# A change to a kernel

A Trainium2 kernel in raw Bass. Each change is traced through the code before it is run; then its result is given, and at the end why.

## The inputs

From the reference program:

~~~python
D_MODEL = 1024
BATCH = 1
SEQ = 256
DEPTH = 1
N_META = 16
BLOCK = 128
LEAD_PAD = BLOCK - N_META
SB_HEAD_DIM = 64
SB_WIDTH = D_MODEL // 2
SB_HEADS = SB_WIDTH // SB_HEAD_DIM
HG_HEAD_DIM = 128
HG_WIDTH = D_MODEL - SB_WIDTH
HG_HEADS = HG_WIDTH // HG_HEAD_DIM
MIX_WIDTH = SB_WIDTH + HG_WIDTH
IN_SPLITS = [SB_WIDTH, SB_WIDTH, SB_WIDTH, HG_WIDTH, HG_WIDTH, HG_WIDTH, HG_WIDTH]
IN_PROJ_WIDTH = sum(IN_SPLITS)
N_GROUPS = 4
EXPERTS_PER_GROUP = 8
N_EXPERTS = N_GROUPS * EXPERTS_PER_GROUP
TOP_K_IN_GROUP = 2
EXPERT_FF = D_MODEL // 2
MOE_BLOCK = 128
EPS = 1e-6
DEPTH_2 = 2
N_MEM = 256
HEAD_DIM = 64
MAIN_W = 3 * D_MODEL // 4
N_HEADS = MAIN_W // HEAD_DIM
MEM_HEADS = 4
MEM_W = D_MODEL - MAIN_W
MEM_HEAD_DIM = MEM_W // MEM_HEADS
MIX_W = MAIN_W + MEM_W
NSA_KV_HEADS = 1
NSA_KV_W = NSA_KV_HEADS * HEAD_DIM
CMP_LEN = 32
CMP_STRIDE = 16
CMP_HIDDEN = 4 * HEAD_DIM
SLC_BLOCK = 64
SLC_TOPK = 16
WINDOW = 512
NSA_Q_CHUNK = 64
FORCE_SCORE = 1.0e4
MOBA_BLOCK = 256
def setup_inputs(seed=0):
    out = dict(first_inputs(seed))
    for name, value in second_inputs(seed + 1).items():
        if name != "x":
            out[name + "_2"] = value
    return out
def setup_inputs(seed=0):
    import zlib
    import numpy as np
    out = dict(_drawn_inputs(seed))
    spreads = {}
    factors = {'hg_gain': 3.282,
     'g_ffn': 2.777,
     'b_router_group': 7.214,
     'b_router_expert': 6.059,
     'g_final': 2.701,
     'a_cmp_pe_k_2': 8.0,
     'a_cmp_w1_k_2': 3.085,
     'a_cmp_w2_k_2': 3.262,
     'a_cmp_pe_v_2': 6.098,
     'a_w_mem_kv_2': 2.828,
     'b_w_mem_kv_2': 2.88,
     'ffn_conv_b_2': 8.0}
    for name, (base, spread) in spreads.items():
        noise = np.random.default_rng([zlib.crc32(name.encode()), seed]).standard_normal(out[name].shape)
        drawn = base * np.exp(spread * noise) if base else spread * noise
        out[name] = jnp.asarray(drawn.astype(out[name].dtype))
    for name, factor in factors.items():
        out[name] = (out[name] * factor).astype(out[name].dtype)
    return out
~~~

## The kernel

This version passes the check below. Parts that the changes do not touch are left out, as marked.

~~~python
from contextlib import ExitStack
import concourse.bass as bass
import numpy as np
from concourse import mybir
F32 = mybir.dt.float32
BF16 = mybir.dt.bfloat16
U8 = mybir.dt.uint8
U32 = mybir.dt.uint32
I32 = mybir.dt.int32
ALU = mybir.AluOpType
ACT = mybir.ActivationFunctionType
AX = mybir.AxisListType
P = 128
T = 256
TB = T // P
D = 1024
KT = D // P
# ... lines 18 to 20 left out
RING = 6
HALF = 512
SB_HEADS, SB_D = 8, 64
HG_HEADS = 4
GROUPS, PER_GROUP = 4, 8
EXPERTS = GROUPS * PER_GROUP
FF_E = 512
HEADS, HD = 12, 64
PAIRS = HEADS // 2
MEM = 256
MEM_PAIRS = 2
SCALE = HD ** -0.5
CMP_LEN, CMP_STRIDE, CMP_HID = 32, 16, 256
N_CMP = (T - CMP_LEN) // CMP_STRIDE + 1
CMP_PAD = 16
BUCKETS, MAX_DIST = 32, 128
D_FF = 2816
FFT = D_FF // P
STEPS_F = FFT // 2
SLOTS = 64
PASSES = T // SLOTS
ALPHA = 4.0 ** 0.25
EPS, LN_EPS = 1e-6, 1e-5
# ... lines 44 to 49 stand in the diff
DIST_FWD = 512
FWD_ZERO = (CMP_PAD - 1) * CMP_STRIDE + CMP_LEN - 1
PACK = {"g_mix": (0, 8), "g_ffn": (8, 8), "lb": (16, 8), "sb_gain": (24, 4), "hg_gain": (28, 4),
        "pe_k": (32, 16), "pe_v": (48, 16), "conv_b": (64, 44), "g_final": (108, 8)}
PACK_ROWS = 116
CONV_ROWS = 3 * FFT
LAYER_PACK = {"ln1_g": (CONV_ROWS, 8), "ln1_b": (CONV_ROWS + 8, 8), "ln2_g": (CONV_ROWS + 16, 8), "ln2_b": (CONV_ROWS + 24, 8)}
LAYER_ROWS = CONV_ROWS + 32
def bucket_table():
    def rows(dist):
        n = np.maximum(dist, 0)
        half = BUCKETS // 2
        nf = np.maximum(n, 1).astype(np.float32)
        large = half + (np.log(nf / half) / np.float32(np.log(MAX_DIST / half)) * (BUCKETS - half)).astype(np.int32)
        bucket = np.where(n < half, n, np.minimum(large, BUCKETS - 1))
        out = np.zeros((BUCKETS + 1, len(dist)), np.float32)
        out[bucket, np.arange(len(dist))] = dist >= 0
        out[BUCKETS] = dist < 0
        return out
    return np.concatenate([rows(T - 1 - np.arange(DIST_REV)), rows(np.arange(DIST_FWD) - FWD_ZERO)], 1)
def ring_units():
    order = [("mem_kv_a", 0), ("mem_kv_b", 0)]
    order += [("w_in", c) for c in (4, 3, 5, 6, 0, 1, 2)]
# ... lines 73 to 86 left out
class Jobs:
    def __init__(self, banks):
        self.jobs, self.at, self.banks = [], {}, banks
    def add(self, name, engine, n):
        self.at[name] = len(self.jobs)
        self.jobs += [engine] * n
    def add_part(self, name, i, engine):
        self.at[name, i] = len(self.jobs)
        self.jobs.append(engine)
    def number(self, name, i=0):
        return self.at[name, i] if (name, i) in self.at else self.at[name] + i
    def bank(self, name, i=0):
# ... lines 99 to 102 left out
def first_block_order():
    return [("hgg", 0), ("kmT", 0), ("s0", 0), ("hgg", 1), ("k1T", 0), ("s1", 0),
            ("sbq", 0), ("level", 0), ("sbq", 1), ("level", 1), ("sbk", 0), ("level", 2), ("sbk", 1), ("level", 3),
            ("sbk", 2), ("level", 4), ("sbk", 3), ("level", 5), ("sbv", 0), ("level", 6), ("sbv", 1), ("level", 7),
            ("sbv", 2)]
def plan_jobs():
    j = Jobs(4)
    j.add("memT", "A", 4)
    j.add("mem_a", "A", 2)
    j.add("mem_b", "A", 2)
    j.add("pack", "A", 1)
    j.add("dist", "A", 2)
    j.add("aT", "V", KT)
    j.add("hgf", "A", 4)
    j.add("hgq", "A", 2)
    j.add("hgi", "A", 3)
    for what, i in first_block_order():
        if what in ("kmT", "s0", "k1T", "s1"):
            j.add(what, "V" if what == "s1" else "A", 1)
        elif what == "level":
            j.add(f"level{i}", "V", 2)
        else:
            j.add_part(what, i, "A")
    for i in range(16 + 2):
        if i < 16:
# ... lines 128 to 134 stand in the diff
    j.add("router", "V", 1)
    j.add("pos", "V", 1)
    j.add("cbT", "V", 1)
    j.add("xTa", "A", 3)
    j.add("xTa_last", "V", 1)
    j.add("a_q", "A", 3)
    j.add("a_kv", "A", 2)
    j.add("a_v", "A", 1)
    j.add("cmp_h", "A", 1)
    j.add("cmp_hT", "A", 2)
    j.add("cmp_kv", "A", 1)
    j.add("cmp_l", "V", 2)
    j.add("a_qm", "A", 1)
    j.add("cmp_pT", "A", 2)
    j.add("a_out", "V", 4)
    j.add("xTf0", "A", 3)
    j.add("xTf0_last", "V", 1)
    j.add("xTb", "A", 3)
    j.add("xTb_last", "V", 1)
    j.add("b_k", "A", 3)
    j.add("b_v", "A", 4)
    j.add("b_q", "A", 3)
    j.add("b_qm", "A", 1)
    j.add("b_out", "V", 4)
    j.add("xTf1", "A", 3)
    j.add("xTf1_last", "V", 1)
# ... lines 161 to 173 left out
def build(nc, x, meta_tokens, lb_logits, g_mix, w_in, sb_gain, hg_gain, w_out, g_ffn, w_router_group,
# ... lines 175 to 183 left out
    with ExitStack() as ctx:
        def sb(name, shape, dt=F32):
            return ctx.enter_context(nc.sbuf_tensor(name, shape, dt))
        def sem(name):
            return ctx.enter_context(nc.semaphore(name))
        bank = [ctx.enter_context(nc.psum_tensor(f"bank{i}", [P, HALF], F32)) for i in range(8)]
        ring = sb("ring", [P, RING, UNIT])
        X = sb("X", [P, TB, D])
        R = sb("R", [P, TB, D])
        XT = sb("XT", [P, KT, S1])
        rowvec = sb("rowvec", [P, 2, D])
# ... lines 195 to 198 left out
        zeros = sb("zeros", [P, HALF], BF16)
# ... lines 200 to 223 left out
        logf = take(4 * S1, 4, S1)
# ... lines 225 to 229 left out
        lev = [take(4 * T, 4, T) for _ in range(2)]
        at_score = used[0]
        score = take(8 * P, 8, P)
        at_hgi = used[0]
        hgi = take(3 * HALF, 3, HALF)
        hgg = take(2 * HALF, 2, HALF)
        S0 = take(HALF)
        S1t = take(HALF)
# ... lines 238 to 241 left out
        meta = arena[0:META, at_beta:at_beta + D]
        pack = view(at_score, 3 * P, 3, P)
        junk = view(at_lev, D)
        zm = [view(at_lev + 4 * T + i * S1, S1) for i in range(2)]
        rflat = R[:, :, :].rearrange("p a b -> p (a b)")
# ... lines 247 to 250 left out
        sbv = vflat[:, 0:3 * HALF].rearrange("p (a b) -> p a b", b=HALF)
        kT_rows = vflat[:, 3 * HALF:4 * HALF]
# ... lines 253 to 268 left out
        turned_sb = [take(HALF) for _ in range(2)]
        hidden_T = [v[:, 0:256] for v in turned_sb]
        give = [v[:, 256:HALF] for v in turned_sb]
        gated = take(TB * 4 * SLOTS, TB, 4 * SLOTS)
        yrow = [take(HALF) for _ in range(2)]
# ... lines 274 to 291 left out
        mixT = XT[:, :, 0:T]
        memT = XT[:, :, 0:MEM]
# ... lines 294 to 303 left out
        job_done = sem("job_done")
        emptied_a, emptied_v = sem("emptied_a"), sem("emptied_v")
# ... lines 306 to 308 left out
        stat_ready = sem("stat_ready")
        lbound_ready = sem("lbound_ready")
        hg_sig, hg_f, hg_log, hg_q = sem("hg_sig"), sem("hg_f"), sem("hg_log"), sem("hg_q")
        hg_arg, hg_exp, hg_fac = sem("hg_arg"), sem("hg_exp"), sem("hg_fac")
        z_ready, sig_ready, w_ready, wT_ready, sb_out = (sem("z_ready"), sem("sig_ready"), sem("w_ready"),
                                                        sem("wT_ready"), sem("sb_out"))
        wT_used = sem("wT_used")
# ... lines 316 to 349 left out
        def to_fill(pe, name, i=0):
            n = jobs.number(name, i)
            if n >= jobs.banks:
                engine, count = jobs.emptied(n - jobs.banks)
                pe.wait_ge(emptied[engine], count)
            return bank[n % jobs.banks]
        def filled(engine, name, i=0):
            n = jobs.number(name, i)
            engine.wait_ge(job_done, n + 1)
            return bank[n % jobs.banks]
        def wait_emptied(engine, name, i=0):
            who, count = jobs.emptied(jobs.number(name, i))
            engine.wait_ge(emptied[who], count)
# ... lines 363 to 368 left out
            def step(instruction):
                count[0] += 1
                instruction.then_inc(semaphore, 1)
                engine.wait_ge(semaphore, count[0])
# ... lines 373 to 386 left out
        def sm(at, n):
            return small[:, at:at + n]
# ... lines 389 to 394 left out
        def _(sp):
# ... lines 396 to 425 left out
            def wait_read(n):
                what, c = units[n]
                if (what, c) in last_job:
                    sp.wait_ge(job_done, jobs.number(*last_job[what, c]) + 1)
# ... lines 430 to 435 left out
            def load(n):
# ... lines 437 to 445 left out
                elif what[:-1] == "ffn_out":
                    rows = slice(c * 4 * P, min((c + 1) * 4 * P, D_FF))
# ... lines 448 to 457 left out
            sp.dma_start(R[:, :, :], mem_2[0].rearrange("(b p) d -> p b d", p=P)).then_inc(in_mem, 16)
            load(0)
            sp.dma_start(X[:, :, :], x[0].rearrange("(b p) d -> p b d", p=P)).then_inc(in_x, 16)
# ... lines 461 to 492 left out
            with sp.Fori(1, EXPERTS // 2) as i:
                for u in range(6):
                    n = base + u
                    w = (w_expert_gate, w_expert_up, w_expert_down)[u % 3]
                    rows = w.shape[2]
                    src = w[0].rearrange("e k n -> (e k) n")[bass.ds(i * (2 * rows) + (u // 3) * rows, rows), :]
# ... lines 499 to 503 left out
            with sp.If(more > 0):
                for k in ("gate", "up", "down"):
                    sp.wait_ge(moe[k], EXPERTS)
                with sp.Fori(0, more) as p:
                    with sp.Fori(0, EXPERTS // 2) as i:
                        sp.wait_ge(ov["done"], p * EXPERTS + i * 2 + 1)
                        for u in range(6):
                            w = (w_expert_gate, w_expert_up, w_expert_down)[u % 3]
                            rows = w.shape[2]
                            src = kmaj(w[0].rearrange("e k n -> (e k) n")[bass.ds(i * (2 * rows) + (u // 3) * rows, rows), :])
# ... lines 514 to 517 left out
            for tb in range(TB):
                sp.wait_ge(ln_done, 8 + tb)
                sp.dma_start(out[0, tb * P:(tb + 1) * P, :], X[:, tb, :]).then_inc(stored, 16)
            sp.wait_ge(stored, 16 * TB)
        @block.tensor
        def _(pe):
            def transposes(name, i, pairs):
                out_bank = to_fill(pe, name, i)
                for (rows, at, n), src in pairs:
                    last = pe.transpose(out_bank[0:rows, at:at + n], src, ident[0:n, 0:n])
                last.then_inc(job_done, 1)
            def product(dst, pairs):
                for k, (lhsT, rhs) in enumerate(pairs):
                    last = pe.matmul(dst, lhsT, rhs, start=k == 0, stop=k == len(pairs) - 1)
                return last
            def to_cols(name, rows, tiles=KT):
                for j in range(tiles // 2):
                    transposes(name, j, [((P, r * T + tb * P, P), rows[:, tb, (2 * j + r) * P:(2 * j + r + 1) * P])
                                         for r in range(2) for tb in range(TB)])
            def normed_to_cols(name, before):
                for tb in range(TB):
                    pe.wait_ge(normed, before + tb + 1)
                    for j in range(2):
                        transposes(*((name + "_last", 0) if (tb, j) == (1, 1) else (name, 2 * tb + j)), [((P, r * P, P), X[:, tb, (4 * j + r) * P:(4 * j + r + 1) * P]) for r in range(4)])
# ... lines 542 to 546 left out
            to_cols("memT", R)
            wait_emptied(pe, "memT", 3)
            for key, name in (("mem_kv_a", "mem_a"), ("mem_kv_b", "mem_b")):
                w = wait_weights(pe, (key, 0)).rearrange("p (k n) -> p k n", n=HALF)
                b = to_fill(pe, name, 0)
                for m in range(2):
                    last = product(b[:, m * MEM:(m + 1) * MEM], [(w[:, k, m * P:(m + 1) * P], memT[:, k, :]) for k in range(KT)])
                last.then_inc(job_done, 1)
                b = to_fill(pe, name, 1)
                for m in range(2):
                    last = product(b[:, m * MEM:(m + 1) * MEM], [(memT[:, k, m * P:(m + 1) * P], w[:, k, MEM:2 * MEM]) for k in range(KT)])
                last.then_inc(job_done, 1)
# ... lines 559 to 564 left out
            for i, (at, n) in enumerate(((0, DIST_REV), (DIST_REV, DIST_FWD))):
                b = to_fill(pe, "dist", i)
                pe.matmul(b[0:HEADS, 0:n], dist_rel, dist_sb[:, at:at + n], start=True, stop=True).then_inc(job_done, 1)
            pe.wait_ge(rows_ready, 1)
            wait_emptied(pe, "mem_b", 1)
            for k in range(KT):
                cut = slice(k * P, (k + 1) * P)
                transposes("aT", k, [((P, 0, META), meta[:, cut])] + [((P, META + tb * P, P), R[:, tb, cut]) for tb in range(TB)])
            for k in range(KT):
                wait_emptied(pe, "aT", k)
            def w_in_unit(c):
                return wait_weights(pe, ("w_in", c)).rearrange("p (k n) -> p k n", n=HALF)
            def cols_job(name, i, c, wide):
                w = w_in_unit(c)
                b = to_fill(pe, name, i)
                for r in range(1 if wide else 2):
                    m, n, src = (i, S1, slice(0, S1)) if wide else (2 * i + r, T, slice(META, S1))
                    last = product(b[:, r * T:r * T + n], [(w[:, k, m * P:(m + 1) * P], XT[:, k, src]) for k in range(KT)])
                last.then_inc(job_done, 1)
            def rows_job(name, i, c):
                w = w_in_unit(c)
                b = to_fill(pe, name, i)
                at, n = ((META, P), (META + P, P), (0, META))[i]
                product(b[0:n, :], [(XT[:, k, at:at + n], w[:, k, :]) for k in range(KT)]).then_inc(job_done, 1)
# ... lines 589 to 592 left out
            for i in range(3):
                rows_job("hgi", i, 5)
            def meta_keys():
                pe.wait_ge(hg_fac, 1)
                b = to_fill(pe, "kmT")
                for h in range(HG_HEADS):
                    last = pe.transpose(b[0:META, h * P:(h + 1) * P], fmeta[:, h, :], ident[:, :])
                last.then_inc(job_done, 1)
            def meta_state():
                b = to_fill(pe, "s0")
                wait_emptied(pe, "kmT")
                for h in range(HG_HEADS):
                    cut = slice(h * P, (h + 1) * P)
                    last = pe.matmul(b[:, cut], kT_rows[0:META, cut], hgi[0:META, 2, cut], start=True, stop=True)
                last.then_inc(job_done, 1)
            def block_keys():
                pe.wait_ge(hg_fac, 2)
                b = to_fill(pe, "k1T")
                for h in range(HG_HEADS):
                    last = pe.transpose(b[:, h * P:(h + 1) * P], lev[1][:, h, 0:P], ident[:, :])
                last.then_inc(job_done, 1)
            def block_state():
                b = to_fill(pe, "s1")
                wait_emptied(pe, "k1T")
                for h in range(HG_HEADS):
                    cut = slice(h * P, (h + 1) * P)
                    last = pe.matmul(b[:, cut], kT_rows[:, cut], hgi[:, 0, cut], start=True, stop=True)
                last.then_inc(job_done, 1)
            def level_products(level):
                if level < 7:
                    pe.wait_ge(hg_fac, level + 3)
                for i in range(2):
                    b = to_fill(pe, f"level{level}", i)
                    for c in range(4):
                        h, tb = (4 * i + c) // 2, c % 2
                        cut = slice(tb * P, (tb + 1) * P)
                        if level < 7:
                            left = right = lev[level % 2][:, h, cut]
                        else:
                            left, right = hgk[:, h, META + tb * P:META + (tb + 1) * P], hgq[:, h, cut]
                        last = pe.matmul(b[:, c * P:(c + 1) * P], left, right, start=True, stop=True)
                    last.then_inc(job_done, 1)
            for what, i in first_block_order():
# ... lines 636 to 649 left out
                elif what == "hgg":
                    rows_job("hgg", i, 6)
                elif what == "sbv":
                    rows_job("sbv", i, 2)
            def sb_unit(i):
                tb, h = divmod(i, SB_HEADS)
                return tb, h, META + (tb + 1) * P, slice(SB_D * (h % 2), SB_D * (h % 2) + SB_D)
            def sb_scores(i):
                tb, h, w, half = sb_unit(i)
                b = to_fill(pe, f"z{i}")
                pe.matmul(b[:, 0:w], sbq[half, h // 2, tb * P:(tb + 1) * P], sbk[half, h // 2, 0:w],
                          start=True, stop=True).then_inc(job_done, 1)
            def sb_transpose(i):
                tb, h, w, half = sb_unit(i)
                pe.wait_ge(w_ready, i + 1)
                src = beta[i % 2]
                b = to_fill(pe, f"wT{i}")
                last = pe.transpose(b[0:META, 0:P], src[:, 0:META], ident[:, :])
                for k in range(tb + 1):
                    last = pe.transpose(b[:, (k + 1) * P:(k + 2) * P], src[:, META + k * P:META + (k + 1) * P], ident[:, :])
                last.then_inc(job_done, 1)
            def sb_values(i):
                tb, h, w, half = sb_unit(i)
                wait_emptied(pe, f"wT{i}")
                dst = bank[4 + tb][:, h * SB_D:(h + 1) * SB_D]
                cut = slice(h * SB_D, (h + 1) * SB_D)
# ... lines 676 to 681 stand in the diff
                if 2 <= i < 18:
# ... lines 683 to 697 stand in the diff
                for tb in range(TB):
                    for n, key in enumerate(keys):
                        w = wait_weights(pe, key).rearrange("p (k n) -> p k n", n=HALF)
                        b = to_fill(pe, name, 2 * tb + n)
                        product(b[:, :], [(lhs[:, k, tb * P:(tb + 1) * P], w[:, k, :]) for k in range(KT)]).then_inc(job_done, 1)
            wait_emptied(pe, "mT", 3)
            rows_from("w_out", [("w_out", 0), ("w_out", 1)], mixT)
            pe.wait_ge(rows_ready, 3)
            to_cols("x2T", R)
            wait_emptied(pe, "x2T", 3)
            pe.wait_ge(in_small, 16 * 6)
            b = to_fill(pe, "router")
            for tb in range(TB):
                last = product(b[:, tb * 64:tb * 64 + 36], [(XT[:, k, tb * P:(tb + 1) * P], w_router[:, k, :]) for k in range(KT)])
            last.then_inc(job_done, 1)
            pe.wait_ge(gate_ready, 1)
            b = to_fill(pe, "pos")
            sel = [sm(650 + EXPERTS * tb, EXPERTS) for tb in range(TB)]
            everyone = ones[:, 0:P]
            product(b[:, 0:EXPERTS], [(tri[:, :], sel[0])])
            product(b[:, EXPERTS:2 * EXPERTS], [(everyone, sel[0]), (tri[:, :], sel[1])])
            product(b[:, 2 * EXPERTS:3 * EXPERTS], [(everyone, sel[0]), (everyone, sel[1])]).then_inc(job_done, 1)
            pe.wait_ge(tables_in, 16 * 3)
            b = to_fill(pe, "cbT")
# ... lines 722 to 725 left out
            last.then_inc(job_done, 1)
            for name in ("router", "pos", "cbT"):
                wait_emptied(pe, name)
            def clear_y():
                for y in range(4):
                    pe.matmul(bank[4 + y][:, :], zeros[:, 0:P], zeros[:, :], start=True, stop=False)
            def down(hidden, w, first_block=None):
                for tb in range(TB):
                    for n in range(2):
                        for q in range(2):
                            last = pe.matmul(bank[4 + 2 * tb + n][:, :], hidden[:, q, tb * P:(tb + 1) * P],
                                             w[:, q, n * HALF:(n + 1) * HALF], start=False, stop=first_block is not None and q == 1)
# ... lines 738 to 740 left out
            def up(bank_at, tiles):
                for ab, weights_of in enumerate(tiles):
                    last = product(bank[bank_at][:, ab * T:(ab + 1) * T],
                                   [(weights_of(k), XT[:, k, 0:T]) for k in range(KT)])
                return last
            base = first_unit["moe"]
            def gather(i):
                for k in range(KT):
                    dst = bank[2 + k // 4][:, (k % 4) * P:(k % 4 + 1) * P]
                    last = product(dst, [(R[:, tb, k * P:(k + 1) * P], pair_pick(tb, i)) for tb in range(TB)])
                return last
            def halves(e, at, w):
                for k in range(KT):
                    for j in range(2):
                        last = pe.matmul(bank[e % 2][64 * j:64 * j + 64, at:at + 256], xg_tile(e % 2, k),
                                         w[:, k, 256 * j:256 * j + 256], start=k == 0, stop=k == KT - 1)
                return last
            def turn(e):
                for q in range(2):
                    pe.transpose(bank[e % 2][:, q * P:(q + 1) * P], hid[e % 2][:, q * P:(q + 1) * P], ident[:, :])
                for tb in range(TB):
                    last = pe.transpose(bank[e % 2][:, 256 + tb * P:256 + (tb + 1) * P], gated[:, tb, e % 2 * P:(e % 2 + 1) * P], ident[:, :])
                return last
            def outputs(e, w):
                for f in range(4):
                    j, q = divmod(f, 2)
                    lhsT = hidden_T[e % 2][:, q * P + 64 * j:q * P + 64 * j + 64]
                    for n in range(2):
                        last = pe.matmul(bank[e % 2][64 * n:64 * n + 64, :], lhsT, w[:, f, n * HALF:(n + 1) * HALF],
                                         start=f == 0, stop=f == 3)
                return last
            def combine(e, start=False):
                for tb in range(TB):
                    for n in range(2):
                        half = slice(64 * n, 64 * n + 64)
                        last = pe.matmul(bank[4 + 2 * tb + n][:, :], give[e % 2][half, tb * P:(tb + 1) * P], yrow[e % 2][half, :],
                                         start=start, stop=False)
                return last
            def weights_of(e, which):
                n = base + 3 * e + which
                return ring[:, n % RING, :].rearrange("p (k n) -> p k n", n=D if which == 2 else HALF)
# ... lines 782 to 859 left out
            for y in range(4):
                last = pe.matmul(bank[4 + y][:, :], zeros[:, 0:P], zeros[:, :], start=False, stop=True)
            last.then_inc(sums_ready, 1)
            attention = [0]
            def attend(layer):
                mine = [u for u, key in enumerate(att) if key[0] == layer]
                def scores(u):
# ... lines 867 to 870 left out
                    for seg in range(2):
                        r = h % 2 if kind == "nsa" else seg
                        half = slice(64 * r, 64 * r + 64)
# ... lines 874 to 877 left out
                        dst = bank[u % 4][:, seg * w:(seg + 1) * w] if kind == "nsa" else bank[2 * (u % 2) + seg][:, 0:w]
# ... lines 879 to 939 left out
            def tiles(name, job, w_of_tiles):
# ... lines 941 to 943 left out
                last.then_inc(job_done, 1)
# ... lines 945 to 948 left out
            twice(b, T, a_cols(832, 64)).then_inc(job_done, 1)
            b = to_fill(pe, "a_kv", 1)
            twice(b, 0, a_cols(896, 64))
            twice(b, T, a_cols(1024, 64)).then_inc(job_done, 1)
# ... lines 953 to 955 left out
            last.then_inc(job_done, 1)
# ... lines 957 to 963 left out
            last.then_inc(job_done, 1)
            wait_emptied(pe, "cmp_h")
            for kv in range(2):
                b = to_fill(pe, "cmp_hT", kv)
                rows = slice(32 * kv, 32 * kv + N_CMP)
                for m in range(2):
                    last = pe.transpose(b[:, m * CMP_PAD:m * CMP_PAD + N_CMP], hrow[rows, m * P:(m + 1) * P], ident[rows, rows])
                last.then_inc(job_done, 1)
# ... lines 972 to 978 left out
            last.then_inc(job_done, 1)
            wait_emptied(pe, "cmp_kv")
            for tb in range(TB):
# ... lines 982 to 985 left out
                last.then_inc(job_done, 1)
            tiles("a_qm", 0, [a_cols(1188 + r * P, P) for r in range(2)])
            pe.wait_ge(cmp_x, 2)
            for j, n in enumerate((2, 1)):
# ... lines 990 to 994 left out
                last.then_inc(job_done, 1)
# ... lines 996 to 1033 left out
            wk = [wait_weights(pe, ("kv", c)).rearrange("p (k n) -> p k n", n=HALF) for c in range(3)]
# ... lines 1035 to 1038 left out
            for i, (tb, at, n) in enumerate([(tb, at, n) for at, n in ((768, 256), (1024, 512)) for tb in range(TB)]):
                b = to_fill(pe, "b_v", i)
                product(b[:, 0:n], [(XT[:, k, tb * P:(tb + 1) * P], kv_cols(at, n)(k)) for k in range(KT)]).then_inc(job_done, 1)
            wq = [wait_weights(pe, ("b_in", c)).rearrange("p (k n) -> p k n", n=HALF) for c in range(2)]
# ... lines 1043 to 1056 left out
        def _(act):
# ... lines 1058 to 1070 left out
            act.wait_ge(stat_ready, 1)
# ... lines 1072 to 1089 left out
            act.activation(logf[:, :, :], logf[:, :, :], ACT.Ln).then_inc(hg_log, 1)
# ... lines 1091 to 1118 left out
            def sb_sigmoids(i):
                w = META + (i // SB_HEADS + 1) * P
                wait_emptied(act, f"z{i}")
                if i >= 2:
                    act.wait_ge(w_ready, i - 1)
                    act.wait_ge(job_done, jobs.number(f"wT{i - 2}") + 1)
                act.activation(beta[i % 2][:, 0:w], zm[i % 2][:, 0:w], ACT.Sigmoid)
                act.activation(keep[i % 2][:, 0:w], zm[i % 2][:, 0:w], ACT.Sigmoid, scale=-1.0).then_inc(sig_ready, 1)
            def sb_transposed(i):
                tb = i // SB_HEADS
                b = filled(act, f"wT{i}")
                if i >= 2:
                    act.wait_ge(wT_used, i - 1)
# ... lines 1132 to 1138 left out
            act.wait_ge(stat_ready, 2)
# ... lines 1140 to 1152 left out
            act.wait_ge(stat_ready, 3)
# ... lines 1154 to 1197 left out
            for tb in range(TB):
                act.wait_ge(y_used, tb + 1)
                act.activation(R[:, tb, :], X[:, tb, :], ACT.Square, accum_out=sm(10 + tb, 1)).then_inc(sq_ready, 1)
            for tb in range(TB):
                act.wait_ge(stat_ready, 4 + tb)
# ... lines 1203 to 1249 left out
            for j, n in enumerate((2, 1)):
                empty("cmp_pT", j, (pcT[:, 2 * j:2 * j + n, :], lambda b, n=n: b[:, 0:n * T].rearrange("p (a t) -> p a t", t=T), ACT.Copy))
            def attend(layer):
                mine = [u for u, key in enumerate(att) if key[0] == layer]
# ... lines 1254 to 1260 left out
                def trans(u):
# ... lines 1262 to 1265 left out
                    act.activation(pT[u % 2][:, 0:n], bank[4 + u % 2][:, 0:n], ACT.Copy).then_inc(at_tc, 1)
# ... lines 1267 to 1272 left out
            def norm_root(k):
                for tb in range(TB):
                    act.wait_ge(stat_ready, 6 + 2 * k + tb)
                    act.activation(sm(600 + tb, 1), sm(600 + tb, 1), ACT.Sqrt).then_inc(sq_ready, 1)
            def ffn(layer):
# ... lines 1278 to 1280 left out
                def gelu_step(j, k):
                    for q in range(2):
# ... lines 1283 to 1285 left out
                        act.activation(work[(2 * j + q) % 4], bank[2 * (j % 2) + q][:, 0:T], ACT.Identity,
# ... lines 1287 to 1305 left out
            for i, (tb, at, n) in enumerate([(tb, at, n) for at, n in ((0, 256), (256, 512)) for tb in range(TB)]):
# ... lines 1307 to 1316 left out
        def _(dve):
            step = chained(dve, dve_step)
            tt, ts, stt = dve.tensor_tensor, dve.tensor_scalar, dve.scalar_tensor_tensor
            def emptied_self():
                dve.wait_ge(emptied_v, emptied_self.count)
            emptied_self.count = 0
            def count_emptied(instruction):
                emptied_self.count += 1
                instruction.then_inc(emptied_v, 1)
            dve.memset(arena[BUCKETS:BUCKETS + 1, at_hgi + 900:at_hgi + 900 + HEADS], NEG).then_inc(dist_ready, 1)
            dve.wait_ge(sq_ready, 1)
            step(ts(sm(3, 2), sm(0, 2), 1.0 / D, EPS, ALU.mult, ALU.add))
            ts(small[0:META, 5:6], small[0:META, 2:3], 1.0 / D, EPS, ALU.mult, ALU.add).then_inc(stat_ready, 1)
            dve.wait_ge(sq_ready, 2)
            step(dve.reciprocal(sm(3, 3), sm(3, 3)))
            dve.wait_ge(job_done, jobs.number("memT", 3) + 1)
            ts(meta, meta, small[0:META, 5:6], None, ALU.mult)
            for tb in range(TB):
                last = ts(R[:, tb, :], X[:, tb, :], sm(3 + tb, 1), None, ALU.mult)
# ... lines 1336 to 1341 left out
            for k in range(KT):
                b = filled(dve, "aT", k)
                at = PACK["g_mix"][0] + k
                count_emptied(ts(XT[:, k, :], b[:, 0:S1], cols[:, at:at + 1], None, ALU.mult))
# ... lines 1346 to 1349 left out
            step(ts(sm(20, 4), sm(16, 4), -1.0, 1.0, ALU.mult, ALU.add))
            for h in range(HG_HEADS):
                wait_emptied(dve, "hgf", h)
                ts(logf[:, h, :], logf[:, h, :], sm(20 + h, 1), sm(16 + h, 1), ALU.mult, ALU.add)
                last = ts(hgk[:, h, :], hgk[:, h, :], sm(20 + h, 1), None, ALU.mult)
# ... lines 1355 to 1357 left out
            for h in range(HG_HEADS):
                dve.tensor_tensor_scan(bmeta[:, h, :], ones[:, 0:META], logf[:, h, 0:META], 0.0, ALU.mult, ALU.add)
                for c in range(TB):
                    last = dve.tensor_tensor_scan(bcum[:, h, c * P:(c + 1) * P], ones[:, 0:P],
                                                  logf[:, h, META + c * P:META + (c + 1) * P], 0.0, ALU.mult, ALU.add)
            step(last)
            tt(fmeta[:, :, :], bmeta[:, :, META - 1:META].broadcast_to([P, 4, META]), bmeta[:, :, :], ALU.subtract).then_inc(hg_arg, 1)
            tt(lev[1][:, :, 0:P], bcum[:, :, P - 1:P].broadcast_to([P, 4, P]), bcum[:, :, 0:P], ALU.subtract).then_inc(hg_arg, 1)
# ... lines 1366 to 1371 left out
            def level_args(level):
                half = P >> (level + 1)
                left, right = flat_sides(bcum[:, :, :], half)
                to_left, to_right = flat_sides(lev[level % 2][:, :, :], half)
                shape = list(left.shape)
                ref = left[:, :, half - 1:half].broadcast_to(shape)
                tt(to_left, ref, left, ALU.subtract)
                tt(to_right, right, ref, ALU.subtract).then_inc(hg_arg, 1)
            def level_factors(level):
                half = P >> (level + 1)
                dve.wait_ge(hg_exp, level + 3)
                to_left, to_right = sides(lev[level % 2][:, :, :], half)
                tt(to_left, to_left, sides(hgk[:, :, META:S1], half)[0], ALU.mult)
                tt(to_right, to_right, sides(hgq[:, :, :], half)[1], ALU.mult).then_inc(hg_fac, 1)
            def level_scores(level):
                for i in range(2):
                    b = filled(dve, f"level{level}", i)
                    count_emptied(dve.copy_predicated(score[:, 4 * i:4 * i + 4, :],
                                                      level_mask[:, level:level + 1, :].broadcast_to([P, 4, P]),
                                                      b[:, :].rearrange("p (a t) -> p a t", t=P)))
            dve.wait_ge(hg_exp, 1)
            tt(fmeta[:, :, :], fmeta[:, :, :], hgk[:, :, 0:META], ALU.mult).then_inc(hg_fac, 1)
            level_args(0)
            dve.wait_ge(hg_exp, 2)
            tt(lev[1][:, :, 0:P], lev[1][:, :, 0:P], hgk[:, :, META:META + P], ALU.mult).then_inc(hg_fac, 1)
            wait_emptied(dve, "hgq", 1)
            b = filled(dve, "s1")
            wait_emptied(dve, "s0")
            dve.wait_ge(hg_q, 1)
            for h in range(HG_HEADS):
                cut = slice(h * P, (h + 1) * P)
                last = stt(S1t[:, cut], S0[:, cut], sm(24 + h, 1), b[:, cut], ALU.mult, ALU.add)
            count_emptied(last)
            dve.wait_ge(mask_ready, 1)
            for level in range(7):
                if level < 6:
                    if level == 0:
                        dve.wait_ge(job_done, jobs.number("k1T") + 1)
                    else:
                        dve.wait_ge(job_done, jobs.number(f"level{level - 1}", 1) + 1)
                    level_args(level + 1)
                level_factors(level)
                if level >= 1:
                    level_scores(level - 1)
                    emptied_self()
            level_scores(6)
            emptied_self()
            level_scores(7)
            dve.wait_ge(job_done, jobs.number("level6", 1) + 1)
            dve.tensor_copy(lev[0][:, :, :], bcum[:, :, :]).then_inc(hg_arg, 1)
            dve.wait_ge(hg_exp, 10)
            tt(lev[0][:, :, :], lev[0][:, :, :], hgq[:, :, :], ALU.mult).then_inc(hg_fac, 1)
            def sb_masked(i):
                tb = i // SB_HEADS
                w = META + (tb + 1) * P
                b = filled(dve, f"z{i}")
                count_emptied(stt(zm[i % 2][:, 0:w], b[:, 0:w], SCALE, sbmask[:, tb, 0:w], ALU.mult, ALU.add))
            def sb_shares(i):
                tb = i // SB_HEADS
                w = META + (tb + 1) * P
                if i % SB_HEADS < 2:
                    step(dve.memset(keep[i % 2][:, w:w + 1], 1.0))
# ... lines 1434 to 1439 stand in the diff
                    if i >= 2:
                        dve.wait_ge(w_ready, i - 1)
# ... lines 1442 to 1477 stand in the diff
                    for n in range(2):
                        b = filled(dve, name, 2 * tb + n)
                        v = X[:, tb, n * HALF:(n + 1) * HALF]
                        count_emptied(stt(v, v, scale, b[:, :], ALU.mult, ALU.add))
                emptied_self()
            def rms(at, k):
                dve.wait_ge(sq_ready, k + 1)
                ts(sm(at + 2, 2), sm(at, 2), 1.0 / D, EPS, ALU.mult, ALU.add).then_inc(stat_ready, 1)
                dve.wait_ge(sq_ready, k + 2)
                step(dve.reciprocal(sm(at + 2, 2), sm(at + 2, 2)))
            add_rows("w_out", 1.0)
            rms(6, 3)
            for tb in range(TB):
                last = ts(R[:, tb, :], X[:, tb, :], sm(8 + tb, 1), None, ALU.mult)
            last.then_inc(rows_ready, 1)
            per_tb = lambda v: v.rearrange("p (b n) -> p b n", b=TB)
            dve.wait_ge(in_small, 16 * 6)
            b = filled(dve, "router")
            rl = per_tb(sm(650, 72))
            count_emptied(tt(rl, per_tb(b[:, 0:128])[:, :, 0:36], bias36[:, :].unsqueeze(1).broadcast_to([P, TB, 36]), ALU.add))
            emptied_self()
            wide = lambda v, n: v.unsqueeze(2).broadcast_to([P, TB, n])
            iota = lambda n: sm(900, n).unsqueeze(1).broadcast_to([P, TB, n])
            def first_best(dst, src, best, n, scratch, index):
                step(tt(per_tb(scratch), src, wide(best, n), ALU.is_lt))
                step(stt(per_tb(scratch), per_tb(scratch), 100.0, iota(n), ALU.mult, ALU.add))
                step(dve.tensor_reduce(index, per_tb(scratch), axis=AX.X, op=ALU.min))
                step(tt(dst, iota(n), wide(index, n), ALU.is_equal))
            step(dve.reduce_max(sm(722, 2), rl[:, :, 0:GROUPS], axis=AX.X))
            tt(per_tb(sm(200, 8)), rl[:, :, 0:GROUPS], wide(sm(722, 2), GROUPS), ALU.subtract).then_inc(router_arg, 1)
            first_best(per_tb(sm(736, 8)), rl[:, :, 0:GROUPS], sm(722, 2), GROUPS, sm(726, 8), sm(734, 2))
            step(ts(sm(736, 8), sm(736, 8), -1.0, -NEG, ALU.add, ALU.mult))
            el = sm(744, 64).rearrange("p (b g e) -> p b g e", b=TB, g=GROUPS)
            for tb in range(TB):
                last = tt(el[:, tb], rl[:, tb, GROUPS:36].rearrange("p (g e) -> p g e", g=GROUPS),
                          sm(736 + 4 * tb, 4).unsqueeze(2).broadcast_to([P, GROUPS, PER_GROUP]), ALU.add)
            step(last)
            elf = per_tb(sm(744, 64))
            step(dve.reduce_max(sm(808, 2), elf, axis=AX.X))
# ... lines 1517 to 1519 left out
            step(dve.reduce_max(sm(812, 2), elf, axis=AX.X))
# ... lines 1521 to 1523 left out
            step(dve.reduce_sum(sm(816, 2), per_tb(sm(200, 8)), axis=AX.X))
            step(dve.reciprocal(sm(816, 2), sm(816, 2)))
            dve.wait_ge(router_exp, 2)
            step(ts(sm(870, 2), sm(240, 2), 1.0, None, ALU.add))
# ... lines 1528 to 1531 left out
            b = filled(dve, "pos")
            pos = sm(744, 64)
            count_emptied(dve.tensor_copy(sm(744, 96), b[:, 0:96]))
            emptied_self()
            step(dve.reduce_max(sm(840, 1), sm(808, 32), axis=AX.X))
            step(ts(sm(841, 1), sm(840, 1), SLOTS + 0.5, None, ALU.is_ge))
# ... lines 1538 to 1540 left out
            step(ts(pos, pos, 1.0, None, ALU.add))
            step(tt(pos, pos, sm(650, 64), ALU.mult))
            step(ts(pos, pos, -1.0, None, ALU.add))
            def picks(experts):
                at = slice(experts.start * SLOTS, experts.stop * SLOTS)
                n = experts.stop - experts.start
                for tb in range(TB):
                    last = tt(pick[:, tb, at].rearrange("p (e s) -> p e s", s=SLOTS),
                              sm(900, SLOTS).unsqueeze(1).broadcast_to([P, n, SLOTS]),
                              pos[:, tb * EXPERTS + experts.start:tb * EXPERTS + experts.stop].unsqueeze(2).broadcast_to([P, n, SLOTS]),
                              ALU.is_equal)
                return last
            picks(slice(0, 2)).then_inc(moe["picks"], 1)
            picks(slice(2, EXPERTS)).then_inc(moe["picks"], 1)
            weight = sm(200, 64)
            for tb in range(TB):
                last = ts(sm(200 + EXPERTS * tb, EXPERTS), sm(64 + EXPERTS * tb, EXPERTS), sm(870 + tb, 1), None, ALU.mult)
# ... lines 1558 to 1562 left out
            b = filled(dve, "cbT")
            count_emptied(dve.tensor_copy(cbias[:, :, :].rearrange("p a b -> p (a b)"), b[:, 0:2 * HEADS * CMP_PAD]))
            gains = cols[:, PACK["g_ffn"][0]:PACK["g_ffn"][0] + KT]
            def take_gathered(j):
                dst = xg[:, :, :].rearrange("p r (k s) -> p k r s", s=SLOTS)
                for r in range(2):
                    last = tt(dst[:, 4 * j:4 * j + 4, r, :],
                              bank[2 + j][:, :].rearrange("p (k r s) -> p k r s", r=2, s=SLOTS)[:, :, r, :],
                              gains[:, 4 * j:4 * j + 4].unsqueeze(2).broadcast_to([P, 4, SLOTS]), ALU.mult)
                return last
            def hidden(e):
                return tt(hid[e % 2], gact[e % 2], bank[e % 2][:, 256:512], ALU.mult)
            def row(e):
                return dve.tensor_copy(yrow[e % 2], bank[e % 2][:, :])
            def gates_of(i):
                for tb in range(TB):
                    last = tt(gated[:, tb, :].rearrange("p (r c s) -> p r c s", r=2, c=2),
                              pair_pick(tb, i).rearrange("p (r s) -> p r s", r=2).unsqueeze(2).broadcast_to([P, 2, 2, SLOTS]),
                              weight[:, bass.ds(i * 2 + tb * EXPERTS, 2)].unsqueeze(2).unsqueeze(3).broadcast_to([P, 2, 2, SLOTS]),
# ... lines 1582 to 1619 left out
            with dve.If(more > 0):
                dve.memset(sm(860, 1), 0.0).then_inc(ov["done"], 1)
                with dve.Fori(0, more) as p:
                    dve.wait_ge(ov["done"], p * EXPERTS + 1)
                    ts(pos, pos, -float(SLOTS), None, ALU.add).then_inc(ov_places, 1)
                    dve.wait_ge(ov_places, p + 1)
                    picks(slice(0, EXPERTS)).then_inc(ov["picks"], 1)
# ... lines 1627 to 1642 left out
            def empty_last(name, columns):
                b = filled(dve, name + "_last")
                gain, bias = columns
                for r in range(4):
                    k = 4 + r
                    dst, src = XT[:, k, P:2 * P], b[:, r * P:(r + 1) * P]
                    if bias is None:
                        last = ts(dst, src, cols[:, gain + k:gain + k + 1], None, ALU.mult)
                    else:
                        last = ts(dst, src, cols[:, gain + k:gain + k + 1], cols[:, bias + k:bias + k + 1], ALU.mult, ALU.add)
                count_emptied(last)
            for tb in range(TB):
                for n in range(2):
                    v = X[:, tb, n * HALF:(n + 1) * HALF]
                    last = tt(v, v, bank[4 + 2 * tb + n][:, :], ALU.add)
                last.then_inc(y_used, 1)
            for tb in range(TB):
                dve.wait_ge(sq_ready, 6 + tb)
                ts(sm(12 + tb, 1), sm(10 + tb, 1), 1.0 / D, EPS, ALU.mult, ALU.add).then_inc(stat_ready, 1)
            for tb in range(TB):
                dve.wait_ge(sq_ready, 8 + tb)
                step(dve.reciprocal(sm(12 + tb, 1), sm(12 + tb, 1)))
                ts(X[:, tb, :], X[:, tb, :], sm(12 + tb, 1), None, ALU.mult).then_inc(normed, 1)
# ... lines 1666 to 1679 left out
            for tb in range(TB):
# ... lines 1681 to 1686 left out
                tt(heads(lc), heads(lc), sm(564, HEADS).unsqueeze(2).broadcast_to([P, HEADS, CMP_PAD]), ALU.subtract).then_inc(cmp_e, 1)
# ... lines 1688 to 1694 left out
                tt(pc[:, tb, :].rearrange("p (h n) -> p h n", n=32)[:, :, 0:CMP_PAD], heads(lc),
                   sm(576, HEADS).unsqueeze(2).broadcast_to([P, HEADS, CMP_PAD]), ALU.mult).then_inc(cmp_x, 1)
                dve.wait_ge(cmp_x, tb + 1)
            def attend(layer):
                mine = [u for u, key in enumerate(att) if key[0] == layer]
                def biased(u):
# ... lines 1701 to 1705 left out
                    if kind == "nsa":
                        dve.wait_ge(at_l, done)
                        stt(logit[u % LOGITS][:, :, 0:w], bank[u % 4][:, 0:2 * w].rearrange("p (s n) -> p s n", s=2), SCALE,
                            btab[:, h, T - w:T].unsqueeze(1).broadcast_to([P, 2, w]), ALU.mult, ALU.add).then_inc(at_m, 1)
# ... lines 1710 to 1730 left out
                def outputs(u):
# ... lines 1732 to 1737 left out
                    dve.tensor_copy(mixT[:, k, :], bank[6 + g % 2][:, 0:T]).then_inc(at_oc, 1)
# ... lines 1739 to 1746 left out
            def layer_norm(k, add, turned=None):
# ... lines 1748 to 1758 left out
                for tb in range(TB):
# ... lines 1760 to 1764 left out
                    ts(root(tb), sm(629 + 2 * tb, 1), LN_EPS, None, ALU.add).then_inc(stat_ready, 1)
# ... lines 1766 to 1777 left out
                def add(tb, n):
                    b = filled(dve, name, 2 * tb + n)
                    v = X[:, tb, n * HALF:(n + 1) * HALF]
                    count_emptied(stt(v, v, ALPHA, b[:, :], ALU.mult, ALU.add))
                    emptied_self()
                return add
            def add_y(name):
                def add(tb, n):
                    if tb == 0:
                        dve.wait_ge(phase_sems[name]["first"], 1)
                    else:
                        dve.wait_ge(phase_sems[name]["used"], STEPS_F)
                    v = X[:, tb, n * HALF:(n + 1) * HALF]
                    step(stt(v, v, ALPHA, bank[4 + 2 * tb + n][:, :], ALU.mult, ALU.add))
                return add
            def ffn(layer):
# ... lines 1794 to 1796 left out
                def conv_step(j, k):
# ... lines 1798 to 1804 left out
                    for q in range(2):
# ... lines 1806 to 1808 left out
                        tt(hb[j % 2][:, q, :], work[(2 * j + q) % 4], bank[2 * (j % 2) + q][:, T:2 * T], ALU.mult).then_inc(ph["hidden"], 1)
# ... lines 1810 to 1824 left out
        def _(pool):
# ... lines 1826 to 1852 left out
            pool.memset(score[:, :, :], 0.0).then_inc(mask_ready, 1)
# ... lines 1854 to 1861 left out
            pool.wait_ge(job_done, jobs.number("aT", KT - 1) + 1)
# ... lines 1863 to 1867 left out
            pool.wait_ge(job_done, jobs.number("mT", 3) + 1)
# ... lines 1869 to 1885 left out
            def attend(layer):
                for u in [u for u, key in enumerate(att) if key[0] == layer]:
# ... lines 1888 to 1890 left out
                    pool.tensor_tensor(v, v, sm(544 + 8 * (u % LOGITS), 2).unsqueeze(2).broadcast_to([P, 2, w]), ALU.mult).then_inc(at_p, 1)
# ... lines 1892 to 1921 left out
~~~

## The check

Each version is built for the chip and then run in the instruction-level simulator with its race detector on. The run must end, and the outputs must be finite and agree with the reference within bounds. A version can fail by a data race, a semaphore race, a deadlock, NaN or inf, wrong values, a read of memory that it has not written, or a refusal by the build. The simulator fills memory that was never written with NaN and refuses most reads of bytes that still belong to an earlier tile.

## Change 1, to the kernel above

~~~diff
--- before.py
+++ after.py
@@ -44,6 +44,7 @@
 NEG = -1e30
 TINY = 1e-30
 ARENA = 13700
+HG_OUT = (4, 8)
 LOGITS = 4
 A_CUTS = (0, 512, 960, 1444)
 DIST_REV = 384
@@ -128,7 +129,8 @@
             j.add(f"z{i}", "V", 1)
         if i >= 2:
             j.add(f"wT{i - 2}", "A", 1)
-    j.add("ohg", "V", 2)
+        if i in HG_OUT:
+            j.add_part("ohg", HG_OUT.index(i), "V")
     j.add("mT", "A", 4)
     j.add("w_out", "V", 4)
     j.add("x2T", "A", 4)
@@ -676,6 +678,15 @@
                 wT = wTs[i % 2]
                 product(dst, [(wT[0:META, 0:P], sbv[0:META, 2, cut])] +
                         [(wT[:, (k + 1) * P:(k + 2) * P], sbv[:, k, cut]) for k in range(tb + 1)]).then_inc(wT_used, 1)
+            def hg_outputs(tb):
+                pe.wait_ge(hg_fac, 10)
+                b = to_fill(pe, "ohg", tb)
+                state = (S0, S1t)[tb]
+                for h in range(HG_HEADS):
+                    cut = slice(h * P, (h + 1) * P)
+                    last = product(b[:, cut], [(score[:, 2 * h + tb, :], hgi[:, tb, cut]),
+                                               (lev[0][:, h, tb * P:(tb + 1) * P], state[:, cut])])
+                last.then_inc(job_done, 1)
             for i in range(16 + 3):
                 if i < 16:
                     sb_scores(i)
@@ -683,15 +694,8 @@
                     sb_transpose(i - 2)
                 if i >= 3:
                     sb_values(i - 3)
-            pe.wait_ge(hg_fac, 10)
-            for tb in range(TB):
-                b = to_fill(pe, "ohg", tb)
-                state = (S0, S1t)[tb]
-                for h in range(HG_HEADS):
-                    cut = slice(h * P, (h + 1) * P)
-                    last = product(b[:, cut], [(score[:, 2 * h + tb, :], hgi[:, tb, cut]),
-                                               (lev[0][:, h, tb * P:(tb + 1) * P], state[:, cut])])
-                last.then_inc(job_done, 1)
+                if i in HG_OUT:
+                    hg_outputs(HG_OUT.index(i))
             pe.wait_ge(rows_ready, 2)
             to_cols("mT", R)
             def rows_from(name, keys, lhs):
@@ -1434,6 +1438,29 @@
                 dve.wait_ge(sig_ready, i + 1)
                 step(dve.tensor_tensor_scan(zm[i % 2][:, w - 1::-1], keep[i % 2][:, w:0:-1], ones[:, 0:w], 1.0, ALU.mult, ALU.mult))
                 tt(beta[i % 2][:, 0:w], beta[i % 2][:, 0:w], zm[i % 2][:, 0:w], ALU.mult).then_inc(w_ready, 1)
+            waiting = XT[:, :, :].rearrange("p k t -> p (k t)")[:, 0:4 * HALF].rearrange("p (a n) -> p a n", n=HALF)
+            squares = logf[:, :, :].rearrange("p a b -> p (a b)")[:, 0:HALF]
+            head_parts = ((SB_HEADS, SB_D, 30), (HG_HEADS, P, 38))
+            def heads_arrived(part, tb):
+                n, d, at = head_parts[part]
+                rows = waiting[:, 2 * tb + part, :]
+                if part == 1:
+                    b = filled(dve, "ohg", tb)
+                    wait_emptied(dve, "sbv", 2)
+                    count_emptied(dve.tensor_copy(rows, b[:, :]))
+                    emptied_self()
+                else:
+                    dve.wait_ge(wT_used, SB_HEADS * (tb + 1))
+                    step(dve.tensor_copy(rows, bank[4 + tb][:, :]))
+                step(tt(squares, rows, rows, ALU.mult))
+                ms = sm(at + 12 * tb, n)
+                step(dve.reduce_sum(ms, squares.rearrange("p (h d) -> p h d", d=d), axis=AX.X))
+                last = ts(ms, ms, 1.0 / d, EPS, ALU.mult, ALU.add)
+                if part == 1:
+                    step(last)
+                    last = tt(rows, rows, hgg[:, tb, :], ALU.mult)
+                return last
+            wait_emptied(dve, "hgg", 1)
             dve.wait_ge(mask_ready, 3)
             for i in range(17):
                 if i < 16:
@@ -1442,36 +1469,18 @@
                     sb_masked(i)
                 if i >= 1:
                     sb_shares(i - 1)
-            dve.wait_ge(wT_used, 16)
-            for tb in range(TB):
-                last = dve.tensor_copy(R[:, tb, 0:HALF], bank[4 + tb][:, :])
-            last.then_inc(sb_out, 1)
-            for tb in range(TB):
-                b = filled(dve, "ohg", tb)
-                count_emptied(dve.tensor_copy(R[:, tb, HALF:D], b[:, :]))
-            emptied_self()
-            for tb in range(TB):
-                last = tt(lev[tb][:, :, :].rearrange("p a b -> p (a b)"), R[:, tb, :], R[:, tb, :], ALU.mult)
-            step(last)
-            for tb in range(TB):
-                sq = lev[tb][:, :, :].rearrange("p a b -> p (a b)")
-                dve.reduce_sum(sm(30 + 12 * tb, 8), sq[:, 0:HALF].rearrange("p (h d) -> p h d", d=SB_D), axis=AX.X)
-                last = dve.reduce_sum(sm(38 + 12 * tb, 4), sq[:, HALF:D].rearrange("p (h d) -> p h d", d=P), axis=AX.X)
-            step(last)
-            for tb in range(TB):
-                ts(sm(30 + 12 * tb, 8), sm(30 + 12 * tb, 8), 1.0 / SB_D, EPS, ALU.mult, ALU.add)
-                last = ts(sm(38 + 12 * tb, 4), sm(38 + 12 * tb, 4), 1.0 / P, EPS, ALU.mult, ALU.add)
-            last.then_inc(stat_ready, 1)
+                if i in HG_OUT:
+                    step(heads_arrived(1, HG_OUT.index(i)))
+                if i == 12:
+                    step(heads_arrived(0, 0))
+            heads_arrived(0, 1).then_inc(stat_ready, 1)
             dve.wait_ge(sq_ready, 3)
             step(dve.reciprocal(sm(30, 24), sm(30, 24)))
-            wait_emptied(dve, "hgg", 1)
-            for tb in range(TB):
-                for at, n, d, r in ((0, SB_HEADS, SB_D, 30), (HALF, HG_HEADS, P, 38)):
-                    v = R[:, tb, at:at + HALF].rearrange("p (h d) -> p h d", d=d)
-                    last = tt(v, v, sm(r + 12 * tb, n).unsqueeze(2).broadcast_to([P, n, d]), ALU.mult)
-            step(last)
-            for tb in range(TB):
-                last = tt(R[:, tb, HALF:D], R[:, tb, HALF:D], hgg[:, tb, :], ALU.mult)
+            for part, (n, d, at) in enumerate(head_parts):
+                for tb in range(TB):
+                    split = lambda v: v.rearrange("p (h d) -> p h d", d=d)
+                    last = tt(split(R[:, tb, part * HALF:(part + 1) * HALF]), split(waiting[:, 2 * tb + part, :]),
+                              sm(at + 12 * tb, n).unsqueeze(2).broadcast_to([P, n, d]), ALU.mult)
             last.then_inc(rows_ready, 1)
             def add_rows(name, scale):
                 for tb in range(TB):
~~~

### Trace

1. The diff, hunk by hunk.
 - `HG_OUT = (4, 8)` is new.
 - `plan_jobs` drops the trailing `ohg` pair and adds `ohg` part 0 after `z4`, `wT2` and part 1 after `z8`, `wT6`.
 - On PE, the `ohg` products move into `hg_outputs(tb)`. It is called at i=4 and i=8, and its wait on `hg_fac` 10 moves with it.
 - On DVE, new views `waiting` (XT, 4 rows of 512) and `squares` (logf, 512) appear, with `heads_arrived`. The wait on `hgg` 1 moves ahead of the loop.
 - The DVE loop calls `heads_arrived(1, 0)`, `(1, 1)` and `(0, 0)` at i=4, 8 and 12. The tail block is replaced, the `sb_out` increment is gone, and the final scaling writes R from `waiting`.

2. Do the job order and the program orders agree? The plan reads z3, wT1, z4, wT2, ohg0, z5, wT3. PE at i=4 runs `sb_scores(4)`, `sb_transpose(2)`, `sb_values(1)` (no job), then `hg_outputs(0)`. DVE at i=4 runs `sb_masked(4)`, `sb_shares(3)`, then empties ohg0, and z5 only at i=5. The V jobs are therefore emptied as z4, ohg0, z5, the order in which `jobs.emptied` counts them. At i=8 the order is z8, wT6, ohg1, z9 on all sides. `number` looks up `(name, i)` first, so `add_part` resolves.

3. Can a bank be refilled early? ohg0 takes the bank of the job four back, z3, and `to_fill` waits for its emptying. After that z5 waits for wT1, wT3 for z4, z6 for wT2 and wT4 for ohg0. ohg1 waits for z7. At the end mT0 waits for z15 and mT1 to mT3 for wT13 to wT15. Each wait names the real previous owner of the bank, and `count_emptied` sits on the DVE copy that reads it.

4. Does the new DVE wait at i=4 close a cycle? DVE waits for ohg0. PE must first pass `sb_transpose(2)`, which needs `w_ready` 3; `sb_shares(2)` gave that at i=3. PE also needs wT1 emptied by ACT for `sb_values(1)`. ACT's loop is left out, but its position is bounded. `sb_sigmoids(5)` needs wT3 done, and PE issues wT3 after `sb_values(1)`. The passing kernel must therefore have wT1's emptying ahead of sigmoids 5 on ACT. Sigmoids 4 needs z4 emptied, `w_ready` 3 and wT2, all available without DVE going past i=4. There is no cycle.

5. The same at i=8 and i=12. ohg1 needs `w_ready` 7 and wT5 emptied, both reachable with DVE stopped after `sb_shares(7)`. At i=12 `wT_used` 8 means `sb_values(7)`, which PE runs at i=10 after `sb_transpose(8)` with `w_ready` 9. DVE has already given 12. The tail wait, `SB_HEADS * (tb + 1)` = 16, is the old one and follows `sb_shares(15)`.

6. Are the inputs of ohg ready at i=4? `hg_fac` counts 1, 2, seven levels to 9, and 10 after the multiply into `lev[0]`; all of these precede the DVE loop. For `score`, `level_scores(7)` has no self wait, but ohg0's wait for z3 on `emptied_v` is a higher count than level7's. `lev[0]` spans 1024 columns at `at_lev` and zm starts at `at_lev + 4 * T`, so the sigmoid traffic misses it. hgi, S0 and S1t were already read after this loop, so reading them sooner meets the same bytes.

7. Is DVE reading bank 4 at i=12 a PSUM conflict? Units 0 to 7 write `bank[4]` and units 8 to 15 write `bank[5]`. After `wT_used` 8 PE's value products touch only bank 5, and jobs use banks 0 to 3. The Trainium skill's PSUM page makes different banks safe. PE next writes bank 4 in `combine`, behind `rows_ready` 2 and later.

8. Is XT free for `waiting`? It has 8*272 = 2176 columns and 2048 are used. Its readers are PE projections, the last of them `sbv` 2. `filled(dve, "ohg", tb)` and `wait_emptied(dve, "sbv", 2)` both follow that job. `sbv` itself cannot lie in XT, because its first rows are emptied while later `rows_job` calls still read XT. The next writer of XT is ACT, emptying mT; PE fills mT only after `rows_ready` 2, which sits on the final DVE multiply reading `waiting`.

9. Same-engine hazards. The Trainium skill's VectorE page says DVE read-after-write is unsafe without a semaphore. The part 1 copy is followed by `emptied_self()`, the part 0 copy by `step`. The square and `reduce_sum` are both stepped. In part 1 the `ts` is stepped, then the gate multiply, stepped by the caller. `squares` is rewritten only after the previous reduction was stepped.

10. Statistics. Columns are 30–37 and 38–41 for tb 0, 42–49 and 50–53 for tb 1, filling `sm(30, 24)`. One increment brings `stat_ready` to 2; the other three groups were stepped earlier. ACT returns `sq_ready` 3, and the reciprocal is stepped.

11. Values. Squares are taken before the gate multiplies `rows`, so the mean square is ungated. The gate and the inverse root commute. Row `2 * tb + part` is the same on write and read, and R receives part 0 in 0:512 and part 1 in 512:1024, as before. hgg comes from the emptying of `hgg` 1, now awaited before the loop.

12. R is now written only after `wT_used` 16 and `sq_ready` 3, no earlier than the old copies. Whatever lives in `rflat` during the loop keeps its bytes.

13. Does something live in `logf` during the loop? The printed readers are the scans, which finish before `hg_arg`. The view definitions at 238-241 and 247-250 are left out, so an alias of sbk or another live buffer is not visible. No printed line shows one.

14. Does anybody wait on `sb_out`? No printed line does. Names beside it, such as `z_ready`, also have no printed use. A wait in a left-out line would hang, but PE's visible path is ordered by `rows_ready`.

15. Weighing: no printed line yields a fault. The riskiest new access is the DVE write into XT at i=4, closed by `filled(dve, "ohg", tb)` with `wait_emptied(dve, "sbv", 2)`. The `squares` view of `logf` is the remaining uncertainty. The forecast is a pass.

Verdict before the run: it passes the check (chance of passing: 80 in 100).

### Result

The version passed the check.

## Why change 1 passed

A near version failed with a data race:

~~~text
PsumBankConflict: PSUM bank conflict (core 0): PE WRITE(bank3) and the earlier DVE READ(bank3) both use PSUM bank 3, partitions 0-31, and nothing orders them: the earlier instruction is DVE instruction #115 and engine PE is only synchronized with DVE instructions through #114.
Prior Instruction I-4990 : DVE TensorCopy wait:S[emptied_a]>=34 out=[dt.float32@XT_set+512:[[2176, 128], [1, 512]]] in=[dt.float32@bank3_set:[[512, 128], [1, 512]]]  update:S[emptied_v]++1
[cut]
~~~

From that version to this one:

~~~diff
--- before.py
+++ after.py
@@ -1470,6 +1470,6 @@
                 if i >= 1:
                     sb_shares(i - 1)
-                if i - 1 in HG_OUT:
-                    step(heads_arrived(1, HG_OUT.index(i - 1)))
+                if i in HG_OUT:
+                    step(heads_arrived(1, HG_OUT.index(i)))
                 if i == 12:
                     step(heads_arrived(0, 0))
~~~

The easiest place to break was the order in which DVE empties its jobs. `emptied_v` is only a count. The plan lists z4, wT2, ohg 0, z5, so ohg 0 must be the DVE emptying right after z4. This version keeps that: `if i in HG_OUT:` runs `heads_arrived(1, HG_OUT.index(i))` after `sb_masked(4)` and before `sb_masked(5)`.

The near version used `i - 1 in HG_OUT`, so `sb_masked(5)` increments `emptied_v` first. Its increment supplies the count planned for ohg 0. Four jobs after ohg 0 comes wT4 (z5, wT3, z6, wT4), which reuses the bank. PE's `to_fill` for wT4 can then pass while ohg 0 is unread. PE's other wait, `w_ready` 5, covers only `sb_shares(4)`, the work just before the copy. This fits PE being ordered through DVE #114 and not #115.

The message names the copy: its output `XT_set+512` is row 1 of `waiting`, part 1 of tb 0, read from bank3. Its wait `emptied_a>=34` is the count for `sbv` 2. The PE write is likely wT4's transposes, since the message prints no PE id. The deciding rule is the kernel's own counting protocol. The PSUM page of the Trainium skill adds that two engines may not use one bank and quadrant at once.

The trace in hindsight. The forecast was right. Steps 2 and 3 decided it: DVE empties z4, ohg 0, z5 in plan order, and wT4 waits for ohg 0. Those are the facts the near version breaks. No step that bears on the verdict is false. Step 13 names only the scans as printed readers of `logf`; ACT's `Ln` and the DVE `ts` before the scans read it too, also ahead of the loop. Step 2 rests on the left-out body of `jobs.emptied`; step 4 rests on ACT's left-out loop, placed by inference; steps 8 and 13 rest on left-out view definitions. The pass settles, for the simulator, step 13's doubt about an alias of `logf` and step 14's doubt about a hidden wait on `sb_out`. It settles nothing about the chip, where the version was not run.

To carry over. When a job is moved inside a loop whose banks are released by a counting semaphore, check that the engine emptying it increments in exactly the planned order, because a neighbouring job's increment can satisfy the count.
